# A change to a kernel

A Trainium2 kernel in Tile for eight cores. Each change is traced through the code before it is run; then its result is given, and at the end why.

## The inputs

From the reference program:

~~~python
D_MODEL = 1024
BATCH = 1
SEQ = 1024
DEPTH = 2
N_A = DEPTH // 2
N_B = DEPTH - N_A
HEAD_DIM = 64
N_HEADS = D_MODEL // HEAD_DIM
N_META = 16
BLOCK = 128
PAD = BLOCK - N_META
D_DECAY_LORA = max(32, int(round(1.8 * D_MODEL ** 0.5 / 32)) * 32)
D_AAA_LORA = max(32, int(round(1.8 * D_MODEL ** 0.5 / 32)) * 32)
D_MV_LORA = max(32, int(round(1.3 * D_MODEL ** 0.5 / 32)) * 32)
D_GATE_LORA = max(32, int(round(0.6 * D_MODEL ** 0.8 / 32)) * 32)
D_FF = int(math.ceil(8 * D_MODEL / 3 / 256)) * 256
CONV_WIDTH = 3
GN_EPS = 64e-5
RMS_EPS = 1e-6
kernel_name = "yoco_rwkv7_stickbreaking_hybrid"
~~~

The reference program's inputs, by name, type and shape, before any split over the cores:

~~~text
x: bfloat16 [1, 1024, 1024]
meta_tokens: bfloat16 [16, 1024]
norm_mix_g: bfloat16 [2, 1024]
norm_ffn_g: bfloat16 [2, 1024]
ffn_up: bfloat16 [2, 1024, 5632]
ffn_conv_w: bfloat16 [2, 3, 5632]
ffn_conv_b: bfloat16 [2, 5632]
ffn_down: bfloat16 [2, 2816, 1024]
rw_mix: bfloat16 [1, 6, 1024]
rw_wr: bfloat16 [1, 1024, 1024]
rw_wk: bfloat16 [1, 1024, 1024]
rw_wv: bfloat16 [1, 1024, 1024]
rw_wo: bfloat16 [1, 1024, 1024]
rw_w0: bfloat16 [1, 1024]
rw_w1: bfloat16 [1, 1024, 64]
rw_w2: bfloat16 [1, 64, 1024]
rw_a0: bfloat16 [1, 1024]
rw_a1: bfloat16 [1, 1024, 64]
rw_a2: bfloat16 [1, 64, 1024]
rw_g1: bfloat16 [1, 1024, 160]
rw_g2: bfloat16 [1, 160, 1024]
rw_kk: bfloat16 [1, 1024]
rw_ka: bfloat16 [1, 1024]
rw_rk: bfloat16 [1, 16, 64]
rw_lnx_g: bfloat16 [1, 1024]
rw_lnx_b: bfloat16 [1, 1024]
rw_v0: bfloat16 [0, 1024]
rw_v1: bfloat16 [0, 1024, 32]
rw_v2: bfloat16 [0, 32, 1024]
kv_norm_g: bfloat16 [1024]
sb_wk: bfloat16 [1024, 1024]
sb_wv: bfloat16 [1024, 1024]
sb_wq: bfloat16 [1, 1024, 1024]
sb_wo: bfloat16 [1, 1024, 1024]
final_norm_g: bfloat16 [1024]
~~~

## The kernel

This version passes the check below. Parts that the changes do not touch are left out, as marked.

~~~python
from contextlib import ExitStack
import numpy as np
import concourse.bass as bass
from concourse import mybir
from concourse.kernels.custom_comms.mesh import tile_mesh_alltoall_device, tile_mesh_allgather_device
AF = mybir.ActivationFunctionType
OP = mybir.AluOpType
BF = mybir.dt.bfloat16
HF = mybir.dt.float16
F32 = mybir.dt.float32
G8 = [list(range(8))]
L, D, NM, T, NC_ = 1040, 1024, 16, 130, 8
E0 = T + 4
E1 = T + 2
FF, F2 = 2816, 5632
C = 64
NCH = 17
LP = NCH * C
NPAIR = 9
LN2 = float(np.log(2.0))
GN_EPS, RMS_EPS = 64e-5, 1e-6
def input_shard_spec():
    ax = ("core_a", "core_b", "hbm")
    return {
        "rw_kk": (None, ax),
        "rw_ka": (None, ax),
        "rw_rk": (None, ax, None),
        "rw_lnx_g": (None, ax),
        "rw_lnx_b": (None, ax),
    }
def _consts():
    p = np.arange(128)[:, None]
    c = np.arange(128)[None, :]
    same = (p // 64) == (c // 64)
    ident = (p == c).astype(np.float32)
    lt = (same & (p < c)).astype(np.float32)
    le = (same & (p <= c)).astype(np.float32)
    gt = (same & (p > c)).astype(np.float32)
    bones = same.astype(np.float32)
    i64 = ((p % 64) == np.arange(64)[None, :]).astype(np.float32)
    nst = -(p > c).astype(np.float32)
    nstc = -(p <= c).astype(np.float32)
    am = (p < c).astype(np.float32)
    parts = dict(ident=ident, mask=np.concatenate([lt, le, lt, le, gt], 1), bones=bones, i64=i64, nst=nst, nstc=nstc, am=am)
    offs, cols, o = {}, [], 0
    for k, v in parts.items():
        offs[k] = (o, v.shape[1])
        cols.append(v)
        o += v.shape[1]
    return np.ascontiguousarray(np.concatenate(cols, 1).astype(np.float16)), offs
def kernel(tc, ins, outs):
    nc = tc.nc
    V, A, P, PE = nc.vector, nc.scalar, nc.gpsimd, nc.tensor
# ... lines 54 to 56 left out
    def evac(out, in_):
        flip[0] ^= 1
        if flip[0]:
            A.copy(out, in_)
        else:
            V.tensor_copy(out, in_)
    cnp, coff = _consts()
    cdram = nc.inline_tensor(cnp, name="consts")
    cpool = tc.sbuf_pool(name="cpool", bufs=1)
    wpool = tc.sbuf_pool(name="wpool", bufs=12)
    with cpool as cp, wpool as wp:
        def slab_rows(w2d, k0, n=4, gate=None, gate_fn=None):
            t = wp.tile([128, 4, 1024], BF, name="slab", tag="slab")
            if gate is not None:
                (gate_fn or P.tensor_copy)(t[0:1, 0, 0:1], gate)
            nc.sync.dma_start(out=t[:, 0:n, :], in_=w2d[k0 * 128:(k0 + n) * 128, :].rearrange("(k p) n -> p k n", p=128))
            return t
        def slab_cols(w2d, c0):
            t = wp.tile([128, 8, 512], BF, name="slabc", tag="slab")
            nc.sync.dma_start(out=t[:], in_=w2d[:, c0:c0 + 512].rearrange("(k p) n -> p k n", p=128))
            return t
        def two(w2d, gate=None, gate_fn=None):
            return [slab_rows(w2d, 0, gate=gate, gate_fn=gate_fn), slab_rows(w2d, 4)]
        def ksl(slabs, kt, m):
            return slabs[kt // 4][:, kt % 4, m * 128:(m + 1) * 128]
        cst = cp.tile([128, cnp.shape[1]], HF, name="cst")
        A.dma_start(out=cst[:, 0:128], in_=cdram[:, 0:128])
        A.preload_act_table_set("natural_log_exp_and_others")
        def cc(name):
            o, n = coff[name]
            return cst[:, o:o + n]
        ident = cc("ident")
        identb = cp.tile([128, 128], BF, name="identb")
        V.tensor_copy(identb[:], ident)
        ones = cp.tile([128, 128], BF, name="ones")
        V.memset(ones[:], 1.0)
        mb = cp.tile([128, E0], BF, name="mb")
        V.memset(mb[:], 1.0)
        V.memset(mb[:, 0:2], 0.0)
        epsr = cp.tile([128, 1], F32, name="epsr")
        V.memset(epsr[:], RMS_EPS)
        epsg = cp.tile([128, 1], F32, name="epsg")
        V.memset(epsg[:], GN_EPS)
        bkk = cp.tile([128, 1], F32, name="bkk")
        V.memset(bkk[:], 10.0 * LN2)
        H = cp.tile([128, 8, E0], F32, name="H")
        VT = cp.tile([128, 112], F32, name="VT")
        CV = [cp.tile([128, 4, 44], F32, name=f"CV{i}") for i in range(2)]
        YG = cp.tile([128, 4 + LP], HF, name="YG")
        V.memset(YG[:, 0:4], 0.0)
        rstack = ExitStack()
        rp = rstack.enter_context(tc.sbuf_pool(name="rcv", bufs=1))
        rcv = {}
        for nme in "kvrg":
            rcv[nme] = rp.tile([128, LP], HF, name=f"r_{nme}")
            P.memset(rcv[nme][:, L:LP], 0.0)
        rwa = rp.tile([128, 2, LP], HF, name="r_wa")
        P.memset(rwa[:, :, L:LP], 0.0)
        p1stack = ExitStack()
        p1 = p1stack.enter_context(tc.sbuf_pool(name="p1", bufs=1))
        AR = p1.tile([128, 2, LP], BF, name="AR")
        ARc = AR[:].rearrange("p a (c s) -> p a c s", s=C)
        PP = p1.tile([128, NCH, C + 1], F32, name="PP")
        aF = p1.tile([128, NCH, C], HF, name="aF")
        bt = p1.tile([128, NCH, C], BF, name="bt")
        kt = p1.tile([128, NCH, C], BF, name="kt")
        bh = p1.tile([128, NCH, C], HF, name="bh")
        kh = p1.tile([128, NCH, C], HF, name="kh")
        bvb = p1.tile([128, LP], HF, name="bvb")
        SS = p1.tile([128, NCH + 1, C], HF, name="SS")
        SBD = p1.tile([128, NCH, 128], HF, name="SBD")
        GT = p1.tile([128, NCH, 128], HF, name="GT")
        ch = lambda t: t[:].rearrange("p (c s) -> p c s", s=C)
        fl = lambda t: t[:].rearrange("p c s -> p (c s)")
        by8 = lambda ap: ap[:, 0:L].rearrange("p (r t) -> p r t", r=8)
        rv = {n: ch(rcv[n]) for n in rcv}
        pieces = [(0, 512), (512, 512), (1024, 64)]
        ET = mybir.EngineType
        with tc.sbuf_pool(name="p0", bufs=1) as sp, tc.psum_pool(name="q0", bufs=8) as pp, tc.manual_schedule(engines={ET.PE, ET.Activation, ET.DVE, ET.SP}):
            def bank(dt=F32):
                return pp.tile([128, 512 if dt is F32 else 1024], dt, name="bk", tag="bk")
            xa = sp.tile([128, 1024], BF, name="xa")
            xm = sp.tile([22, 1024], BF, name="xm")
            offx = nc.s_assert_within(pid * T - 20 * s1, 0, 890, skip_runtime_bounds_check_because="core 0 starts at 0, core 7 at 890")
            xin = ins["x"][0]
            vA = sp.tile([64, 128], BF, name="vA")
            vB = sp.tile([37, 128], BF, name="vB")
# ... lines 144 to 148 left out
            w1t = sp.tile([128, 8, 64], BF, name="w1t")
            a1t = sp.tile([128, 8, 64], BF, name="a1t")
            g1t = sp.tile([128, 8, 160], BF, name="g1t")
            w2t = sp.tile([65, 1024], BF, name="w2t")
            a2t = sp.tile([65, 1024], BF, name="a2t")
            g2a = sp.tile([128, 1024], BF, name="g2a")
            g2b = sp.tile([32, 1024], BF, name="g2b")
# ... lines 156 to 162 left out
            wk = two(ins["rw_wk"][0])
            wr = [slab_rows(ins["rw_wr"][0], 0)]
            nc.sync.dma_start(out=cst[:, 128:], in_=cdram[:, 128:])
            wr.append(slab_rows(ins["rw_wr"][0], 4))
            def vec(nm, r0, n):
                nc.sync.dma_start(out=vB[r0:r0 + n, :], in_=ins[nm][:].flatten().rearrange("(r p) -> r p", p=128))
            for i, nm in enumerate(("rw_kk", "rw_ka", "rw_rk", "rw_lnx_g", "rw_lnx_b")):
                vec(nm, 32 + i, 1)
            wv = [slab_rows(ins["rw_wv"][0], 0)]
            for nm, r0, n in (("norm_ffn_g", 0, 16), ("kv_norm_g", 16, 8), ("final_norm_g", 24, 8)):
                vec(nm, r0, n)
            wv.append(slab_rows(ins["rw_wv"][0], 4))
            nc.sync.dma_start(out=g2a[:], in_=ins["rw_g2"][0, 0:128, :])
            nc.sync.dma_start(out=g2b[:], in_=ins["rw_g2"][0, 128:160, :])
            cvr = sp.tile([88, 2, 2, 128], BF, name="cvr")
# ... lines 178 to 189 left out
            vt = sp.tile([128, 64], F32, name="vt")
            vtb = sp.tile([128, 64], BF, name="vtb")
            V.tensor_copy(vt[:], b[:, 0:64])
            V.tensor_copy(vtb[:], b[:, 0:64])
            V.tensor_copy(VT[:, 0:16], vt[:, 0:16])
            sq = sp.tile([128, 1024], BF, name="sq")
            ss = sp.tile([128, 2], F32, name="ss")
            V.memset(ss[:], 1.0)
            A.activation(sq[:], xa[:], AF.Square, accum_out=ss[:, 0:1])
            nm_ = sp.tile([22, 1024], HF, name="nm_")
            V.scalar_tensor_tensor(nm_[:], xm[:], 1.0, xm[:], OP.mult, OP.mult, accum_out=ss[0:22, 1:2])
            rs = sp.tile([128, 2], F32, name="rs")
            A.activation(rs[:], ss[:], AF.Ln, scale=1.0 / D, bias=epsr[:])
            A.activation(rs[:], rs[:], AF.Exp, scale=-0.5)
            na = sp.tile([128, 1024], HF, name="na")
            V.tensor_scalar(na[:], xa[:], rs[:, 0:1], None, OP.mult)
            V.tensor_scalar(nm_[:], xm[:], rs[0:22, 1:2], None, OP.mult)
            def vb(i, n, k=8):
                return vtb[:, i:i + k].unsqueeze(2).to_broadcast([128, k, n])
            xpn = sp.tile([128, 8, 154], HF, name="xpn")
            V.memset(xpn[:, :, 0:4], 0.0)
# ... lines 211 to 213 left out
            for q in range(2):
# ... lines 215 to 217 left out
                if q == 0:
                    V.tensor_tensor(xpn[:, 0:4, 20:148], b[:, 0:512].rearrange("p (k t) -> p k t", k=4), vb(0, 128, 4), OP.mult)
                else:
                    for k in range(4, 8):
                        A.activation(xpn[:, k, 20:148], b[:, (k % 4) * 128:(k % 4 + 1) * 128], AF.Copy, scale=vt[:, k:k + 1])
# ... lines 223 to 226 left out
            ng = sp.tile([128, 8, T], HF, name="ng")
            dx = sp.tile([128, 8, T], HF, name="dx")
            V.tensor_copy(ng[:], xpn[:, :, bass.ds(off + 4, T)])
            V.tensor_tensor(dx[:], xpn[:, :, bass.ds(off + 3, T)], ng[:], OP.subtract)
            def mix_tile():
                return sp.tile([128, 8, T], HF, name="mx", tag="mx", bufs=4)
            def mixed_v(i):
                m = mix_tile()
                for k in range(8):
                    V.scalar_tensor_tensor(m[:, k, :], dx[:, k, :], vt[:, 16 + 8 * i + k:17 + 8 * i + k], ng[:, k, :], OP.mult, OP.add)
                return m
            def mixed_a(i):
                m = mix_tile()
                for k in range(8):
                    A.activation(m[:, k, :], dx[:, k, :], AF.Copy, scale=vt[:, 16 + 8 * i + k:17 + 8 * i + k])
                V.tensor_tensor(m[:], m[:], ng[:], OP.add)
                return m
            def mixed_p(i):
                m = mix_tile()
                P.tensor_tensor(m[:], dx[:], vb(16 + 8 * i, T), OP.mult)
                P.tensor_tensor(m[:], m[:], ng[:], OP.add)
                return m
            sndt = [wp.tile([128, 4096], HF, name="slabh", tag="slab") for _ in range(2)]
            snd = {}
            swa = sndt[0][:, 0:16 * T].rearrange("p (a k t) -> p a k t", k=8, a=2)
            for i, nme in enumerate("krvg"):
                o = 16 * T if i == 0 else (i - 1) * 8 * T
                snd[nme] = sndt[1 if i else 0][:, o:o + 8 * T].rearrange("p (k t) -> p k t", k=8)
            def a2a(nme):
                tile_mesh_alltoall_device(tc, by8(rcv[nme]), snd[nme], replica_groups=G8)
            xg = mixed_p(5)
            xw = mixed_v(1)
# ... lines 259 to 265 left out
            tw = sp.tile([65, T], HF, name="tw")
            ta = sp.tile([65, T], HF, name="ta")
# ... lines 268 to 272 left out
            for ia, (nme, w2, tt, sc) in enumerate((("w", w2t, tw, -0.5 * float(np.exp(-0.5))), ("a", a2t, ta, -0.5))):
                tmp = sp.tile([128, 8, T], F32, name="tmp", bufs=2)
                for g in range(3):
                    m0, n = 3 * g, min(3, 8 - 3 * g)
                    b = bank()
                    for j in range(n):
# ... lines 279 to 288 left out
            tg1 = sp.tile([128, T], HF, name="tg1")
            tg2 = sp.tile([32, T], HF, name="tg2")
            A.activation(tg1[:], b[:, 0:T], AF.Tanh, scale=0.5)
            A.activation(tg2[:], b2[0:32, 0:T], AF.Tanh, scale=0.5)
            A.preload_act_table_set("natural_log_exp_and_others")
            P.tensor_scalar(tg1[:], tg1[:], 0.5, 0.5, OP.mult, OP.add)
            P.tensor_scalar(tg2[:], tg2[:], 0.5, 0.5, OP.mult, OP.add)
            xr = mixed_p(0)
            xv = mixed_v(3)
            def proj(dst, slabs, src, g0=0, g1=3):
                for g in range(g0, g1):
                    m0, n = 3 * g, min(3, 8 - 3 * g)
                    b = bank()
                    for j in range(n):
                        for k in range(8):
                            PE.matmul(b[:, j * T:(j + 1) * T], ksl(slabs, k, m0 + j), src[:, k, :], start=(k == 0), stop=(k == 7))
                    evac(dst[:, m0:m0 + n, :], b[:, 0:n * T].rearrange("p (m t) -> p m t", m=n))
            proj(snd["k"], wk, xk)
            a2a("k")
            xpr = sp.tile([128, 8, 154], BF, name="xpr")
# ... lines 309 to 318 left out
            A.copy(xpr[:, :, 4:20], b2v[:, :, 6:22])
            P.tensor_copy(H[:], xpr[:, :, bass.ds(off, E0)])
            b = bank(BF)
            PE.transpose(b[:, 0:37], vB[:], identb[0:37, 0:37])
            V.tensor_copy(VT[:, 16:53], b[:, 0:37])
            kkv, kav, rkv, lgv, lbv = (VT[:, 48 + i:49 + i] for i in range(5))
            cum = wp.tile([128, 2048], F32, name="slabf", tag="slab")[:, 0:LP]
            Pinv = wp.tile([128, 2048], F32, name="slabf", tag="slab")[:, 0:LP].rearrange("p (c s) -> p c s", s=C)
            rn = wp.tile([128, 2048], F32, name="slabf", tag="slab")[:, 0:LP]
            hb = wp.tile([128, 4096], HF, name="slabh", tag="slab")
# ... lines 329 to 335 left out
            kam = sp.tile([128, 2], F32, name="kam")
# ... lines 337 to 339 left out
            V.tensor_scalar(by8(fl(t1)), by8(rwa[:, 1, :]), kam[:, 0:1], kam[:, 1:2], OP.mult, OP.add)
            proj(snd["r"], wr, xr)
            a2a("r")
            k2 = sp.tile([128, NCH, C], HF, name="k2")
            V.memset(fl(k2)[:, L:LP], 0.0)
            V.tensor_tensor(by8(fl(k2)), by8(rcv["k"]), by8(fl(t1)), OP.mult)
            ksq = bt
            A.activation(fl(ksq), rcv["k"][:], AF.Square, scale=kkv)
            V.tensor_tensor(Ph, Pinv, PP[:, :, C:C + 1].to_broadcast([128, NCH, C]), OP.mult)
            proj(snd["v"], wv, xv, 0, 1)
            for o, n in pieces:
                b = bank()
# ... lines 352 to 356 left out
            V.tensor_tensor(kt[:], k2[:], Pinv, OP.mult)
            proj(snd["v"], wv, xv, 1, 3)
            a2a("v")
            V.scalar_tensor_tensor(kkn.rearrange("p c s -> p (c s)"), rcv["k"][:], kkv, rn, OP.mult, OP.mult)
            V.tensor_tensor(by8(nbf), by8(kknf), by8(rwa[:, 1, :]), OP.mult)
            V.tensor_tensor(aF[:], kkn, PP[:, :, 0:C], OP.mult)
# ... lines 363 to 365 left out
            for g in range(3):
                m0, n = 3 * g, min(3, 8 - 3 * g)
                b = bank()
                for j in range(n):
                    PE.matmul(b[:, j * T:(j + 1) * T], g2a[:, (m0 + j) * 128:(m0 + j + 1) * 128], tg1[:], start=True, stop=False)
                    PE.matmul(b[:, j * T:(j + 1) * T], g2b[:, (m0 + j) * 128:(m0 + j + 1) * 128], tg2[:], start=False, stop=True)
                A.copy(snd["g"][:, m0:m0 + n, :], b[:, 0:n * T].rearrange("p (m t) -> p m t", m=n))
            a2a("g")
            V.tensor_tensor(ARc[:, 1], rv["r"], PP[:, :, 1:C + 1], OP.mult)
# ... lines 375 to 380 left out
            brk = p1.tile([128, 128], HF, name="brk")
            V.tensor_scalar(brk[:], cc("bones"), rkv, None, OP.mult)
            mones = p1.tile([128, 128], HF, name="mones")
            V.tensor_scalar(mones[:], cc("bones"), 1.0 / 64, None, OP.mult)
            wo0 = two(ins["rw_wo"][0], rcv["v"][0:1, 0:1], A.copy)
        with ExitStack():
            np_ = [128] * 8 + [64]
            flat = lambda t: t[:].rearrange("p c s -> p (c s)")
            btf, ktf, bhf, khf, aFf = flat(bt), flat(kt), flat(bh), flat(kh), flat(aF)
            with tc.sbuf_pool(name="p1b", bufs=5) as st, tc.psum_pool(name="q1b", bufs=8) as pp:
                def b1(dt=F32):
                    return pp.tile([128, 512 if dt is F32 else 1024], dt, name="b1", tag="b1")
                def b2(i=None):
                    return [pp.tile([128, 512], F32, name="b2", tag="b1") for _ in range(2)]
                load = {"A": 0.0, "V": 0.0}
                def ev(out, in_, cols):
                    ca, cv = load["A"] + cols * 0.83 + 60, load["V"] + cols * 1.04 + 65
                    if ca <= cv:
                        load["A"] = ca
                        A.copy(out, in_)
                    else:
                        load["V"] = cv
                        V.tensor_copy(out, in_)
# ... lines 404 to 417 left out
                def finish(g, y):
# ... lines 419 to 422 left out
                    y2 = st.tile([128, 512], BF, name="y2", bufs=1)
# ... lines 424 to 427 left out
                    bo = st.tile([128, 512], HF, name="bo", bufs=1)
                    V.tensor_tensor(bo[:, 0:n], bb[:, 0:n], rcv["v"][:, o:o + n], OP.mult)
                    va = b1()
                    PE.matmul(va[:, 0:n], mones[:], y2[:, 0:n], start=True, stop=True)
                    rs2 = st.tile([128, 512], F32, name="rs2", bufs=1)
                    A.activation(rs2[:, 0:n], va[:, 0:n], AF.Ln, bias=epsg[:])
                    rs3 = st.tile([128, 512], HF, name="rs3", bufs=1)
# ... lines 435 to 437 left out
                    V.scalar_tensor_tensor(y[:, 0:n], bo[:, 0:n], lbv, y[:, 0:n], OP.add, OP.add)
                    P.tensor_tensor(YG[:, 4 + o:4 + o + n], y[:, 0:n], rcv["g"][:, o:o + n], OP.mult)
                ys = [None] * 3
                def pair(p):
                    n = np_[p]
# ... lines 443 to 445 left out
                    MK = st.tile([128, 2, 512], HF, name="MK", bufs=8)
                    MA = st.tile([128, 2, 128], HF, name="MA", bufs=4)
# ... lines 448 to 467 left out
                    TM = st.tile([128, 4, 128], HF, name="TM", bufs=8)
                    b = b1(HF)
                    for i, src in enumerate((rcv["v"][:, t0:t0 + n], aFf[:, t0:t0 + n], bhf[:, t0:t0 + n], khf[:, t0:t0 + n])):
                        PE.transpose(b[0:n, i * 128:(i + 1) * 128], src, ident)
                    ev(TM[0:n], b[0:n, 0:512].rearrange("p (a c) -> p a c", a=4), 512)
                    full = n == 128
                    def npev(b, lo, hi):
                        t = st.tile([128, 2, 320], HF, name="NP", bufs=9)
                        if full:
                            for h in range(2):
                                ev(t[:, h, lo:hi], b[h][:, lo:hi], hi - lo)
                        else:
                            for h in range(2):
                                for o in range(lo, 256, 128):
                                    ev(t[0:n, h, o:o + n], b[h][0:n, o:o + n], n)
                                ev(t[0:n, h, 256:320], b[h][0:n, 256:320], 64)
                        return t
                    b = b2()
                    for h in range(2):
# ... lines 487 to 493 left out
                    for it in range(1, 5):
                        b = b2()
                        last = it == 4
                        for h in range(2):
                            Pm, PT, TT = cur[0:n, h, 0:n], cur[0:n, h, 128:128 + n], cur[0:n, h, 256:320]
                            o = 128 if last else 0
                            PE.matmul(b[h][0:n, o:o + n], PT, Pm, start=True, stop=True)
                            if full and not last:
                                PE.matmul(b[h][:, 128:320], Pm, cur[:, h, 128:320], start=True, stop=False, skip_group_check=True)
                            else:
                                if not last:
                                    PE.matmul(b[h][0:n, 128:128 + n], Pm, PT, start=True, stop=True)
                                PE.matmul(b[h][0:n, 256:320], Pm, TT, start=True, stop=False, skip_group_check=True)
                            PE.matmul(b[h][0:n, 256:320], idn, TT, start=False, stop=True, skip_group_check=True)
                        cur = npev(b, 128 if last else 0, 320)
                        yield
                    b = b1()
                    TF = st.tile([128, 2, 128], HF, name="TF", bufs=4)
                    Xv = st.tile([128, 2, 64], HF, name="Xv", bufs=4)
                    UW = st.tile([128, 2, 128], HF, name="UW", bufs=8)
# ... lines 514 to 518 left out
                    for h in range(2):
                        V.tensor_tensor(TF[0:n, h, 0:n].rearrange("p (a t) -> p a t", t=64), b[0:n, 64 * h:64 * h + 64].unsqueeze(1).to_broadcast([n, n // 64, 64]), cc("bones")[0:n, 0:n].rearrange("p (a t) -> p a t", t=64), OP.mult)
                    load["V"] += 400
                    ev(Xv[0:n].rearrange("p h t -> p (h t)"), b[0:n, 128:256], 128)
# ... lines 523 to 545 left out
                    Qt = st.tile([128, 128], HF, name="Qt", bufs=8)
# ... lines 547 to 550 left out
                def post(p, n, nch, TM, UW, Qt, mk):
                    for c in range(2 * p, 2 * p + nch):
                        scan_chunk(c, TM, UW)
                        yield
                    g = 0 if p < 4 else 1 if p < 7 else 2
                    if p in (0, 4, 7):
                        ys[g] = st.tile([128, 512], HF, name="ysb", bufs=3)
# ... lines 558 to 572 left out
                while live or order or done < NPAIR or tail:
                    if order and tick % 2 == 0:
                        live.append(pair(order.pop(0)))
                    tick += 1
                    for gen in list(live):
                        if next(gen, "end") == "end":
                            live.remove(gen)
                    if done in ready and len(tail) < 3:
                        tail.append(ready.pop(done))
                        done += 1
                    for gen in list(tail):
                        if next(gen, "end") == "end":
                            tail.remove(gen)
        p1stack.close()
        rstack.close()
        def a2a_tokens(sp, src_ap, ne, name):
            snd = sp.tile([128, 8, ne], HF, name="snd" + name)
            V.tensor_copy(snd[:], src_ap)
            r = sp.tile([128, 8, ne], HF, name="rcv" + name)
            tile_mesh_alltoall_device(tc, r[:], snd[:], replica_groups=G8)
            return r
        def windows(buf, start, ne):
            a = buf[:, start:start + ne].unsqueeze(1).to_broadcast([128, 8, ne])
            return bass.AP(a.tensor, a.offset, [a.ap[0], [T, 8], [1, ne]])
        def add_proj(sp, bank, slabs, src, hv, ne):
            for g in range(3):
                m0, n = 3 * g, min(3, 8 - 3 * g)
                b = bank()
                for j in range(n):
                    for k in range(8):
                        PE.matmul(b[:, j * ne:(j + 1) * ne], ksl(slabs, k, m0 + j), src[:, k, :], start=(k == 0), stop=(k == 7))
                V.tensor_tensor(hv[:, m0:m0 + n, :], hv[:, m0:m0 + n, :], b[:, 0:n * ne].rearrange("p (m t) -> p m t", m=n), OP.add)
        def rstd(sp, bank, hv, ne, warm=0):
            b = bank()
            sq = sp.tile([128, 8, E0], BF, name="sqn")
            for k0, k1 in ((0, 3), (3, 6), (6, 8)):
                A.activation(sq[:, k0:k1, 0:ne], hv[:, k0:k1, :], AF.Square)
                for k in range(k0, k1):
                    PE.matmul(b[:, 0:ne], ones[:], sq[:, k, 0:ne], start=(k == 0), stop=(k == 7))
            wb = bank()
            for _ in range(warm):
                PE.matmul(wb[:, 0:3 * ne], ones[:], sq[:, 0:3, 0:ne], start=True, stop=True)
            r = sp.tile([128, E0], F32, name="rstd")
            A.activation(r[:, 0:ne], b[:, 0:ne], AF.Ln, scale=1.0 / D, bias=epsr[:])
            A.activation(r[:, 0:ne], r[:, 0:ne], AF.Exp, scale=-0.5)
            return r
        def normed(out, hv, r, gi, ne):
            for k in range(8):
                V.scalar_tensor_tensor(out[:, k, :], hv[:, k, :], VT[:, gi + k:gi + k + 1], r[:, 0:ne], OP.mult, OP.mult)
        fw = {}
        def ffn_loads(lay):
            up, dn = ins["ffn_up"][lay], ins["ffn_down"][lay]
            cb, dsl = {}, {}
            for i in (0, 5, 6, "d0", 1, 7, "d1", 2, 8, "d2", 3, 9, "d3", 4, 10, "d4", "d5"):
                if isinstance(i, int):
                    cb[i] = slab_cols(up, 512 * i)
                else:
                    j = int(i[1])
                    dsl[j] = slab_rows(dn, 4 * j, min(4, 22 - 4 * j))
            fw[lay] = cb, dsl
        def ffn(lay, hv, ne, mask, extra=None):
            no = ne - 2
            if lay == 0:
                ffn_loads(0)
            cb, dsl = fw[lay]
            if extra is not None:
                extra()
            with tc.sbuf_pool(name="ff", bufs=1) as sp, tc.psum_pool(name="fq", bufs=5) as pp:
                def bank():
                    return pp.tile([128, 512], F32, name="bk", tag="bk")
                r = rstd(sp, bank, hv, ne, 5)
                A.preload_act_table_set("silu_and_others")
                if mask is not None:
                    V.tensor_tensor(r[:, 0:ne], r[:, 0:ne], mask, OP.mult)
                hn = sp.tile([128, 8, ne], HF, name="hn")
                normed(hn, hv, r, 16 + 8 * lay, ne)
                act = sp.tile([128, 22, no], HF, name="act")
                acc = [pp.tile([128, 512], F32, name=f"acc{i}", bufs=1) for i in range(3)]
                w = CV[lay]
                pre = {}
                early = (0, 22, 1, 23)
                for m in early:
                    pre[m] = bank()
                for k in range(8):
                    for m in early:
                        PE.matmul(pre[m][:, 0:ne], cb[m // 4][:, k, (m % 4) * 128:(m % 4) * 128 + 128], hn[:, k, :], start=(k == 0), stop=(k == 7))
                def conv(m):
                    b = pre[m] if m in pre else bank()
                    for k in range(0 if m not in pre else 8, 8):
                        PE.matmul(b[:, 0:ne], cb[m // 4][:, k, (m % 4) * 128:(m % 4) * 128 + 128], hn[:, k, :], start=(k == 0), stop=(k == 7))
                    t = sp.tile([128, no], F32, name="cv", bufs=6)
                    A.activation(t[:], b[:, 2:ne], AF.Identity, scale=w[:, 2, m:m + 1], bias=w[:, 3, m:m + 1])
                    V.scalar_tensor_tensor(t[:], b[:, 1:ne - 1], w[:, 1, m:m + 1], t[:], OP.mult, OP.add)
                    V.scalar_tensor_tensor(t[:], b[:, 0:no], w[:, 0, m:m + 1], t[:], OP.mult, OP.add)
                    return t
                for i in range(22):
                    tg = conv(i)
                    tv = conv(22 + i)
                    sg = sp.tile([128, no], F32, name="sg", bufs=4)
                    A.activation(sg[:], tg[:], AF.Silu)
                    V.tensor_tensor(act[:, i, :], sg[:], tv[:], OP.mult)
                    for m in range(8):
                        PE.matmul(acc[m // 3][:, (m % 3) * no:(m % 3) * no + no], dsl[i // 4][:, i % 4, m * 128:(m + 1) * 128], act[:, i, :], start=(i == 0 and m % 3 == 0), stop=(i == 21), skip_group_check=True)
                ho = hv[:, :, 2:ne]
                for g in range(3):
                    n = min(3, 8 - 3 * g)
                    V.tensor_tensor(ho[:, 3 * g:3 * g + n, :], ho[:, 3 * g:3 * g + n, :], acc[g][:, 0:n * no].rearrange("p (m t) -> p m t", m=n), OP.add)
            return ho
        with tc.sbuf_pool(name="w0", bufs=1) as sp, tc.psum_pool(name="w0q", bufs=4) as pp:
            bank = lambda: pp.tile([128, 512], F32, name="bk", tag="bk")
            yr = a2a_tokens(sp, windows(YG, 0, E0), E0, "y")
            add_proj(sp, bank, wo0, yr, H, E0)
        rstack = ExitStack()
        rp = rstack.enter_context(tc.sbuf_pool(name="rcv1", bufs=1))
        rcv = {n: rp.tile([128, L], HF, name=f"r1_{n}") for n in "kvq"}
        OG = rp.tile([128, 2 + L], HF, name="OG")
        V.memset(OG[:, 0:2], 0.0)
        wstack = ExitStack()
        wp2 = wstack.enter_context(tc.sbuf_pool(name="wpool2", bufs=1))
        wsb = {}
        def load_qkv():
            for n, w in (("k", ins["sb_wk"]), ("q", ins["sb_wq"][0]), ("v", ins["sb_wv"])):
                wsb[n] = []
                for i in range(2):
                    t = wp2.tile([128, 4, 1024], BF, name=f"w2_{n}{i}")
                    nc.sync.dma_start(out=t[:], in_=w[i * 512:(i + 1) * 512, :].rearrange("(k p) n -> p k n", p=128))
                    wsb[n].append(t)
        h2 = ffn(0, H, E0, None, load_qkv)
        wo1 = two(ins["sb_wo"][0])
        ffn_loads(1)
        with tc.sbuf_pool(name="qk", bufs=1) as sp, tc.psum_pool(name="qkp", bufs=4) as pp:
            bank = lambda: pp.tile([128, 512], F32, name="bk", tag="bk")
            ho = h2[:, :, 2:E1]
            r = rstd(sp, bank, ho, T, 5)
            xkv = sp.tile([128, 8, T], HF, name="xkv")
            xq = sp.tile([128, 8, T], HF, name="xq")
            normed(xkv, ho, r, 32, T)
            normed(xq, ho, r, 8, T)
            for nme, src in (("k", xkv), ("q", xq), ("v", xkv)):
                dst = sp.tile([128, 8, T], HF, name="s1" + nme)
                for g in range(3):
                    m0, n = 3 * g, min(3, 8 - 3 * g)
                    b = bank()
                    for j in range(n):
                        for k in range(8):
                            PE.matmul(b[:, j * T:(j + 1) * T], ksl(wsb[nme], k, m0 + j), src[:, k, :], start=(k == 0), stop=(k == 7))
                    bv = b[:, 0:n * T].rearrange("p (m t) -> p m t", m=n)
                    if nme == "q":
                        A.mul(dst[:, m0:m0 + n, :], bv, 0.125)
                    else:
                        evac(dst[:, m0:m0 + n, :], bv)
                tile_mesh_alltoall_device(tc, rcv[nme][:].rearrange("p (r t) -> p r t", r=8), dst[:], replica_groups=G8)
        wstack.close()
        groups = [(0, 384), (384, 384), (768, 272)]
        with tc.sbuf_pool(name="at", bufs=1) as sp, tc.psum_pool(name="atq", bufs=3) as pp:
            vtok = sp.tile([128, 9, 128], HF, name="vtok")
            for g in range(2):
                ks = range(8 * g, min(9, 8 * g + 8))
                b = pp.tile([128, 1024], HF, name="O", bufs=2)
                for k in ks:
                    n = min(128, L - 128 * k)
                    PE.transpose(b[0:n, (k % 8) * 128:(k % 8) * 128 + 128], rcv["v"][:, 128 * k:128 * k + n], ident)
                n = 128 if g == 0 else 16
                V.tensor_copy(vtok[0:n, ks[0]:ks[-1] + 1, :], b[0:n, 0:128 * len(ks)].rearrange("p (k c) -> p k c", c=128))
            am2 = cc("am").unsqueeze(1).to_broadcast([128, 2, 128])
            units = {}
            for q0, qn in groups:
                for kb in range((q0 + qn - 1) // 128, -1, -1):
                    kn = min(128, L - 128 * kb)
                    qs = max(q0, 128 * kb)
                    n = q0 + qn - qs
                    diag = 128 * kb >= q0
                    dn_ = min(128, n)
                    z = pp.tile([128, 2, 512], F32, name="z2")
                    for h in range(2):
                        hs = slice(64 * h, 64 * h + 64)
                        PE.matmul(z[0:kn, h, 0:n], rcv["k"][hs, 128 * kb:128 * kb + kn], rcv["q"][hs, qs:qs + n], start=True, stop=True)
                    s32 = sp.tile([128, 2, 384], F32, name="s32", bufs=3)
                    A.activation(s32[0:kn, :, 0:n], z[0:kn, :, 0:n], AF.Softplus)
                    ls = sp.tile([128, 2, n], HF, name=f"ls{q0}_{kb}")
                    sb_ = sp.tile([128, 2, n], HF, name=f"sb{q0}_{kb}")
                    V.tensor_tensor(ls[0:kn], z[0:kn, :, 0:n], s32[0:kn, :, 0:n], OP.subtract)
                    if diag:
                        P.tensor_tensor(sb_[0:kn, :, 0:dn_], s32[0:kn, :, 0:dn_], am2[0:kn, :, 0:dn_], OP.mult)
                        if n > dn_:
                            P.tensor_copy(sb_[0:kn, :, dn_:n], s32[0:kn, :, dn_:n])
                    else:
                        P.tensor_copy(sb_[0:kn], s32[0:kn, :, 0:n])
                    units[q0, kb] = (kn, qs, n, diag, dn_, ls, sb_)
            state = []
            for q0, qn in groups:
                state.append(dict(q0=q0, qn=qn, kbs=list(range((q0 + qn - 1) // 128, -1, -1)), first=True))
            def step(sd):
                q0, qn = sd["q0"], sd["qn"]
                if sd["first"]:
                    sd["D"] = pp.tile([128, 2, 512], F32, name="z2")
                    sd["O"] = pp.tile([128, 512], F32, name="O", bufs=2)
                kb = sd["kbs"].pop(0)
                kn, qs, n, diag, dn_, ls, sb_ = units[q0, kb]
                Dt, O = sd["D"], sd["O"]
                c0 = qs - q0
                for h in range(2):
                    PE.matmul(Dt[:, h, c0:qn], cc("nst")[0:kn, :], sb_[0:kn, h, :], start=sd["first"], stop=True, skip_group_check=True)
                e = sp.tile([128, 2, 384], F32, name="e", bufs=3)
                V.tensor_tensor(e[0:kn, :, 0:n], Dt[0:kn, :, c0:qn], ls[0:kn], OP.add)
                if kb > 0:
                    for h in range(2):
                        PE.matmul(Dt[:, h, c0:qn], cc("nstc")[0:kn, :], sb_[0:kn, h, :], start=False, stop=True, skip_group_check=True)
                wt = sp.tile([128, 2, 384], HF, name="wt", bufs=3)
                A.activation(wt[0:kn, :, 0:n], e[0:kn, :, 0:n], AF.Exp)
                if diag:
                    P.tensor_tensor(wt[0:kn, :, 0:dn_], wt[0:kn, :, 0:dn_], am2[0:kn, :, 0:dn_], OP.mult)
                for h in range(2):
                    hs = slice(64 * h, 64 * h + 64)
                    PE.matmul(O[hs, c0:qn], vtok[0:kn, kb, hs], wt[0:kn, h, 0:n], start=sd["first"], stop=True, skip_group_check=True)
                sd["first"] = False
                if not sd["kbs"]:
                    evac(OG[:, 2 + q0:2 + q0 + qn], O[:, 0:qn])
                    return False
                return True
            live = [state[2], state[1]]
            rest = [state[0]]
            while live:
                nl = []
                for sd in live:
                    if step(sd):
                        nl.append(sd)
                    elif rest:
                        nl.append(rest.pop(0))
                live = nl
        with tc.sbuf_pool(name="w1", bufs=1) as sp, tc.psum_pool(name="w1q", bufs=4) as pp:
            bank = lambda: pp.tile([128, 512], F32, name="bk", tag="bk")
            orr = a2a_tokens(sp, windows(OG, 0, E1), E1, "o")
            add_proj(sp, bank, wo1, orr, h2, E1)
        rstack.close()
        mb1 = cp.tile([128, E1], BF, name="mb1")
        V.tensor_copy(mb1[:], mb[:, bass.ds(2 * s1, E1)])
        h4 = ffn(1, h2, E1, mb1[:])
        with tc.sbuf_pool(name="fin", bufs=1) as sp, tc.psum_pool(name="finq", bufs=4) as pp:
            bank = lambda dt=F32: pp.tile([128, 512 if dt is F32 else 1024], dt, name="bk", tag="bk")
            r = rstd(sp, bank, h4, T)
            fn = sp.tile([128, 8, T], BF, name="fn")
            normed(fn, h4, r, 40, T)
            om = sp.tile([128, 1024], BF, name="om")
            o2 = sp.tile([2, 1024], BF, name="o2")
            b, b2 = bank(BF), bank(BF)
            for k in range(8):
                PE.transpose(b[:, k * 128:(k + 1) * 128], fn[:, k, 0:128], identb[:])
                PE.transpose(b2[0:2, k * 128:(k + 1) * 128], fn[:, k, 128:130], identb[:])
            V.tensor_copy(om[:], b[:])
            A.copy(o2[:], b2[0:2, :])
            ga = sp.tile([128, 8, 1024], BF, name="ga")
            g2_ = sp.tile([2, 8, 1024], BF, name="g2_")
            tile_mesh_allgather_device(tc, ga[:], om[:], "R p f -> S p R f", replica_groups=G8)
            tile_mesh_allgather_device(tc, g2_[:], o2[:], "R p f -> S p R f", replica_groups=G8)
            out = outs[0][0]
            nc.sync.dma_start(out=out[0:112, :], in_=ga[16:128, 0, :])
            for r_ in range(1, 8):
                (nc.sync if r_ % 2 else A).dma_start(out=out[130 * r_ - 16:130 * r_ + 112, :], in_=ga[:, r_, :])
            for r_ in range(8):
                (nc.sync if r_ % 2 else A).dma_start(out=out[130 * r_ + 112:130 * r_ + 114, :], in_=g2_[:, r_, :])
~~~

## The check

Each version is built for the chip and then run in the instruction-level simulator with its race detector on. The run must end, and the outputs must be finite and agree with the reference within bounds. A version can fail by a data race, a semaphore race, a deadlock, NaN or inf, wrong values, a read of memory that it has not written, or a refusal by the build. The simulator fills memory that was never written with NaN and refuses most reads of bytes that still belong to an earlier tile. Tile gives a tile its slot at its first write; tiles of one tag take their slots in the order in which the code first writes them, while other ready work may be reordered; a deadlock over slots is found when the kernel is built.

## Change 1, to the kernel above

~~~diff
--- before.py
+++ after.py
@@ -71,8 +71,10 @@
                 (gate_fn or P.tensor_copy)(t[0:1, 0, 0:1], gate)
             nc.sync.dma_start(out=t[:, 0:n, :], in_=w2d[k0 * 128:(k0 + n) * 128, :].rearrange("(k p) n -> p k n", p=128))
             return t
-        def slab_cols(w2d, c0):
+        def slab_cols(w2d, c0, gate=None):
             t = wp.tile([128, 8, 512], BF, name="slabc", tag="slab")
+            if gate is not None:
+                P.tensor_copy(t[0:1, 0, 0:1], gate)
             nc.sync.dma_start(out=t[:], in_=w2d[:, c0:c0 + 512].rearrange("(k p) n -> p k n", p=128))
             return t
         def two(w2d, gate=None, gate_fn=None):
@@ -585,9 +587,12 @@
                             tail.remove(gen)
         p1stack.close()
         rstack.close()
-        def a2a_tokens(sp, src_ap, ne, name):
+        def a2a_tokens(sp, bank, src_ap, ne, name):
             snd = sp.tile([128, 8, ne], HF, name="snd" + name)
             V.tensor_copy(snd[:], src_ap)
+            wb = bank()
+            for _ in range(9):
+                PE.matmul(wb[:, 0:3 * ne], ones[:], snd[:, 0:3, :], start=True, stop=True)
             r = sp.tile([128, 8, ne], HF, name="rcv" + name)
             tile_mesh_alltoall_device(tc, r[:], snd[:], replica_groups=G8)
             return r
@@ -616,19 +621,25 @@
             A.activation(r[:, 0:ne], b[:, 0:ne], AF.Ln, scale=1.0 / D, bias=epsr[:])
             A.activation(r[:, 0:ne], r[:, 0:ne], AF.Exp, scale=-0.5)
             return r
-        def normed(out, hv, r, gi, ne):
+        def prescaled(sp, hv, gi, ne, name):
+            t = sp.tile([128, 8, ne], F32, name=name)
             for k in range(8):
-                V.scalar_tensor_tensor(out[:, k, :], hv[:, k, :], VT[:, gi + k:gi + k + 1], r[:, 0:ne], OP.mult, OP.mult)
+                V.tensor_scalar(t[:, k, :], hv[:, k, :], VT[:, gi + k:gi + k + 1], None, OP.mult)
+            return t
+        def normed(out, hg, r, ne):
+            for k in (0, 2, 4, 6):
+                V.tensor_tensor(out[:, k:k + 2, :], hg[:, k:k + 2, :], r[:, 0:ne].unsqueeze(1).to_broadcast([128, 2, ne]), OP.mult)
         fw = {}
-        def ffn_loads(lay):
+        def ffn_loads(lay, gate=None, free=0):
             up, dn = ins["ffn_up"][lay], ins["ffn_down"][lay]
             cb, dsl = {}, {}
-            for i in (0, 5, 6, "d0", 1, 7, "d1", 2, 8, "d2", 3, 9, "d3", 4, 10, "d4", "d5"):
+            for n, i in enumerate((0, 5, 6, "d0", 1, 7, "d1", 2, 8, "d2", 3, 9, "d3", 4, 10, "d4", "d5")):
+                gt = gate if n >= free else None
                 if isinstance(i, int):
-                    cb[i] = slab_cols(up, 512 * i)
+                    cb[i] = slab_cols(up, 512 * i, gt)
                 else:
                     j = int(i[1])
-                    dsl[j] = slab_rows(dn, 4 * j, min(4, 22 - 4 * j))
+                    dsl[j] = slab_rows(dn, 4 * j, min(4, 22 - 4 * j), gate=gt)
             fw[lay] = cb, dsl
         def ffn(lay, hv, ne, mask, extra=None):
             no = ne - 2
@@ -640,12 +651,14 @@
             with tc.sbuf_pool(name="ff", bufs=1) as sp, tc.psum_pool(name="fq", bufs=5) as pp:
                 def bank():
                     return pp.tile([128, 512], F32, name="bk", tag="bk")
-                r = rstd(sp, bank, hv, ne, 5)
-                A.preload_act_table_set("silu_and_others")
+                hg = prescaled(sp, hv, 16 + 8 * lay, ne, "hg")
+                with tc.manual_schedule(engines={mybir.EngineType.Activation}):
+                    r = rstd(sp, bank, hv, ne, 5)
+                    A.preload_act_table_set("silu_and_others")
                 if mask is not None:
                     V.tensor_tensor(r[:, 0:ne], r[:, 0:ne], mask, OP.mult)
                 hn = sp.tile([128, 8, ne], HF, name="hn")
-                normed(hn, hv, r, 16 + 8 * lay, ne)
+                normed(hn, hg, r, ne)
                 act = sp.tile([128, 22, no], HF, name="act")
                 acc = [pp.tile([128, 512], F32, name=f"acc{i}", bufs=1) for i in range(3)]
                 w = CV[lay]
@@ -680,7 +693,7 @@
             return ho
         with tc.sbuf_pool(name="w0", bufs=1) as sp, tc.psum_pool(name="w0q", bufs=4) as pp:
             bank = lambda: pp.tile([128, 512], F32, name="bk", tag="bk")
-            yr = a2a_tokens(sp, windows(YG, 0, E0), E0, "y")
+            yr = a2a_tokens(sp, bank, windows(YG, 0, E0), E0, "y")
             add_proj(sp, bank, wo0, yr, H, E0)
         rstack = ExitStack()
         rp = rstack.enter_context(tc.sbuf_pool(name="rcv1", bufs=1))
@@ -695,19 +708,22 @@
                 wsb[n] = []
                 for i in range(2):
                     t = wp2.tile([128, 4, 1024], BF, name=f"w2_{n}{i}")
+                    P.tensor_copy(t[0:1, 0, 0:1], H[0:1, 7, 0:1])
                     nc.sync.dma_start(out=t[:], in_=w[i * 512:(i + 1) * 512, :].rearrange("(k p) n -> p k n", p=128))
                     wsb[n].append(t)
         h2 = ffn(0, H, E0, None, load_qkv)
         wo1 = two(ins["sb_wo"][0])
-        ffn_loads(1)
+        ffn_loads(1, rcv["v"][0:1, 0:1], 4)
         with tc.sbuf_pool(name="qk", bufs=1) as sp, tc.psum_pool(name="qkp", bufs=4) as pp:
             bank = lambda: pp.tile([128, 512], F32, name="bk", tag="bk")
             ho = h2[:, :, 2:E1]
+            hgk = prescaled(sp, ho, 32, T, "hgk")
+            hgq = prescaled(sp, ho, 8, T, "hgq")
             r = rstd(sp, bank, ho, T, 5)
             xkv = sp.tile([128, 8, T], HF, name="xkv")
             xq = sp.tile([128, 8, T], HF, name="xq")
-            normed(xkv, ho, r, 32, T)
-            normed(xq, ho, r, 8, T)
+            normed(xkv, hgk, r, T)
+            normed(xq, hgq, r, T)
             for nme, src in (("k", xkv), ("q", xq), ("v", xkv)):
                 dst = sp.tile([128, 8, T], HF, name="s1" + nme)
                 for g in range(3):
@@ -802,7 +818,7 @@
                 live = nl
         with tc.sbuf_pool(name="w1", bufs=1) as sp, tc.psum_pool(name="w1q", bufs=4) as pp:
             bank = lambda: pp.tile([128, 512], F32, name="bk", tag="bk")
-            orr = a2a_tokens(sp, windows(OG, 0, E1), E1, "o")
+            orr = a2a_tokens(sp, bank, windows(OG, 0, E1), E1, "o")
             add_proj(sp, bank, wo1, orr, h2, E1)
         rstack.close()
         mb1 = cp.tile([128, E1], BF, name="mb1")
@@ -810,9 +826,10 @@
         h4 = ffn(1, h2, E1, mb1[:])
         with tc.sbuf_pool(name="fin", bufs=1) as sp, tc.psum_pool(name="finq", bufs=4) as pp:
             bank = lambda dt=F32: pp.tile([128, 512 if dt is F32 else 1024], dt, name="bk", tag="bk")
+            hgf = prescaled(sp, h4, 40, T, "hgf")
             r = rstd(sp, bank, h4, T)
             fn = sp.tile([128, 8, T], BF, name="fn")
-            normed(fn, h4, r, 40, T)
+            normed(fn, hgf, r, T)
             om = sp.tile([128, 1024], BF, name="om")
             o2 = sp.tile([2, 1024], BF, name="o2")
             b, b2 = bank(BF), bank(BF)
~~~

### Trace

1. The diff, hunk by hunk.
 - `slab_cols` gains `gate`: a GpSimd one-element copy into a "slab" tile before its DMA.
 - `a2a_tokens` gains `bank`: one more PSUM "bk" tile `wb` and nine matmuls from `snd`.
 - `prescaled` is new: an fp32 tile [128, 8, ne] of `hv * VT[...]`. `normed` now multiplies that tile by `r`, two k-rows at a time.
 - `ffn_loads` gains `gate` and `free`; loads numbered `n >= free` are gated.
 - `ffn` adds `hg` and puts `rstd` and the table preload under a manual schedule of Activation.
 - w0 and w1 pass `bank` to `a2a_tokens`.
 - `load_qkv` writes one element of each `w2_*` tile from `H[0:1, 7, 0:1]` before the DMA.
 - `ffn_loads(1, rcv["v"][0:1, 0:1], 4)` replaces `ffn_loads(1)`.
 - The qk and fin sections use `hgk`, `hgq`, `hgf`.

2. `slab_cols` gate. `P.tensor_copy(t[0:1, 0, 0:1], gate)` writes SBUF, and the DMA then writes all of `t`. Both touch the same tile, so Tile orders the second write after the first. The gated element never survives into a weight. The form is legal as long as `gate` is in SBUF; the Trainium skill's PSUM page says that GpSimd cannot access PSUM. `H` and `rcv["v"]` are both SBUF tiles. What `gate` holds when it is read is a separate question, left to step 8.

3. Warm matmuls in `a2a_tokens`. For ne = E0 = 134 the output is `wb[:, 0:402]`, and for E1 = 132 it is 396; both are under 512 fp32 columns, one bank. `ones` is BF and `snd` is HF, two 16-bit operands, the mix that `ksl(...)` weights with HF `src` already have. `snd` is fully written by `V.tensor_copy(snd[:], src_ap)` before. Each matmul has start=True and stop=True, so each overwrites, and nobody reads `wb`. Pool w0q has four "bk" buffers: `wb` takes one and the three groups of `add_proj` take the other three. w1q is the same. No bank is shared by two live tiles.

4. `prescaled` and `normed`. Old: `hv * VT * r`. New: `t = hv * VT` in fp32, then `t * r`. At k = 0, k = 4 and k = 7 the index `VT[:, gi + k:gi + k + 1]` is the same as before; gi is 16 + 8*lay, 32, 8 and 40 at the same call places. `for k in (0, 2, 4, 6)` covers rows 0-1, 2-3, 4-5 and 6-7, all eight. `r[:, 0:ne].unsqueeze(1).to_broadcast([128, 2, ne])` has the shape of `hg[:, k:k + 2, :]`. Both inputs are SBUF fp32 from partition 0, so no two quadrants are mixed. The product is equal but for fp32 rounding. For layer 1 the mask multiplies `r` before `normed`, and zero columns stay zero. Does `hg` hold an old `hv`? It is computed after w0's or w1's `add_proj` and `hv` is next written at the end of `ffn`, so it is current.

5. The manual schedule of Activation in `ffn`. Inside it Activation runs, in code order, three Squares, Ln, Exp and the preload of the Silu set. The Ln waits for the PE matmuls on `sq`, which wait for the Squares in front of it. No Activation instruction waits on a later one: `b` and `wb` need only free banks of five in fq, and the first user of these is `rstd` itself. There is no cycle in these lines.

6. Space. The largest moment is ffn(0): wpool 12 x 8 KiB = 96 KiB, wpool2 6 x 8 KiB = 48 KiB, rcv1 about 8.1 KiB, cpool about 12 KiB, and the ff pool with `hg` (8 x 134 x 4 = 4288 bytes) about 20 KiB. About 184 KiB stands against about 208 KiB usable. The qk section adds two tiles of 4160 bytes and has a small pool. It fits.

7. `load_qkv` gate. `extra()` is called inside `ffn(0, H, ...)`, after w0's `add_proj(..., H, E0)`. `H[0:1, 7, 0:1]` was written by `P.tensor_copy(H[:], ...)` and updated by group 2 of `add_proj` (m0 = 6, rows 6 and 7). So the read has a writer ahead of it in the code, and the later write of `ho` only starts at column 2. fp32 to BF on one element is a plain copy. It closes.

8. `ffn_loads(1, rcv["v"][0:1, 0:1], 4)`: which `rcv`, and who has written it? After `rstack.close()` the name is rebound: `rcv = {n: rp.tile([128, L], HF, name=f"r1_{n}") for n in "kvq"}`. So the gate is `r1_v`, a new tile of pool rcv1. Writers of `r1_v`: the only one is `tile_mesh_alltoall_device(tc, rcv[nme][:]..., dst[:], ...)` with nme = "v", the third trip of the loop in the qk section. No memset covers it; `V.memset(OG[:, 0:2], 0.0)` is of another tile.
 The order in the code is `h2 = ffn(0, ...)`, `wo1 = two(...)`, `ffn_loads(1, ...)`, and only then `with tc.sbuf_pool(name="qk", ...)`.

9. Running the loads by hand. n = 0, 1, 2, 3 (0, 5, 6, "d0") have `gt = None`. n = 4 (i = 1) has `gt = gate`: `slab_cols` emits `P.tensor_copy(t[0:1, 0, 0:1], gate)`, a read of `r1_v`. n = 6 ("d1") goes through `slab_rows(..., gate=gt)` with `P.tensor_copy`, the same read. n = 16 ("d5") is the last. That makes 13 reads of `r1_v`, all traced before any write of it.

10. Can Tile turn the read into a wait for the later all-to-all? Dependencies are taken from the access history as instructions are traced: a read depends on earlier writes. Here there is none, so the later all-to-all write becomes a write after read and must wait for the copies, the opposite of the intended gate. Contrast `wo0 = two(ins["rw_wo"][0], rcv["v"][0:1, 0:1], A.copy)`, where `a2a("v")` stands earlier in the code.
 A tile has its slot from its first write, and `r1_v` has none at this read. If the build gives an address anyway, rcv1 lies in space that p1, rcv or later pools have used, or in memory still NaN; either way the bytes were not written for `r1_v`. That the DMA overwrites the element later does not remove the read.

11. Fin and w1: `hgf` reads `h4`, written at the end of `ffn(1, ...)`; `OG` is filled by the attention groups before w1's `a2a_tokens`. Nothing further is found there. The omitted lines touch none of these tiles.

12. Weighing. Steps 2 to 7 and 11 close. Step 9 leaves a read of a tile that no instruction has written at that point, on every schedule, since the write is ordered after it. The copied value is overwritten before use, so wrong numbers or NaN in the outputs are not the expected form. A build that rejects the read for lack of a slot is a lesser possibility. The forecast is a failure by reading unwritten memory.

Verdict before the run: it reads memory that it has not written, or goes out of bounds (chance of passing: 4 in 100).

### Result

The version deadlocked.

~~~text
concourse.bass_interp.DeadlockException: Deadlock detected!
Tile slabc_3147 (needed by I-3148, InstTensorCopy from kernel.py::77) is waiting for a slot of tag 'slab' of pool 'wpool' (bufs=12); all of that tag's slots are held by slab_3117, slab_3119, slab_3127, slab_3135, slab_3144, slabc_3121, slabc_3123, slabc_3125, slabc_3129, slabc_3132, slabc_3138, slabc_3141.
Tile z2_3507 (needed by I-3508, InstMatmult from kernel.py::765) is waiting for a slot of tag 'z2' (without tag= or offset=, a tile's tag is its name) of pool 'atq' (bufs=3); all of that tag's slots are held by z2_3478, z2_3487, z2_3497.
If the tiles on a line above must be live at the same time, raise bufs= for their tag or give some of them another tag.
Core 0, ins I-3149, InstDMACopy from kernel.py::78 deadlocked waiting for instruction I-3148, InstTensorCopy from kernel.py::77 to complete in instruction I-3149
Core 0, ins I-3151, InstTensorCopy from kernel.py::77 deadlocked waiting for instruction I-3148, InstTensorCopy from kernel.py::77 to start in instruction I-3151
Core 0, ins I-3152, InstDMACopy from kernel.py::78 deadlocked waiting for instruction I-3151, InstTensorCopy from kernel.py::77 to complete in instruction I-3152
Core 0, ins I-3154, InstTensorCopy from kernel.py::71 deadlocked waiting for instruction I-3151, InstTensorCopy from kernel.py::77 to start in instruction I-3154
Core 0, ins I-3155, InstDMACopy from kernel.py::72 deadlocked waiting for instruction I-3154, InstTensorCopy from kernel.py::71 to complete in instruction I-3155
Core 0, ins I-3155, InstDMACopy from kernel.py::72 deadlocked waiting for instruction I-3151, InstTensorCopy from kernel.py::77 to start in instruction I-3155
Core 0, ins I-3157, InstTensorCopy from kernel.py::77 deadlocked waiting for instruction I-3154, InstTensorCopy from kernel.py::71 to start in instruction I-3157
Core 0, ins I-3158, InstDMACopy from kernel.py::78 deadlocked waiting for instruction I-3154, Inst
~~~

## Trying a fix

Line 77's I-3148 needs a thirteenth slab, slabc_3147. The twelve held are wo1's two and ffn_loads(1)'s first ten, needed until w1 and ffn(1). As step 10 noted, the gates read r1_v before its all-to-all, so that write waits for all 13 copies, I-3148 included; attention needs r1_v to reach w1. The cycle comes from the ffn_loads(1, ...) line. z2_3507, the fourth z2, is likely held up behind the same exchange. The message is cut.
The gate must follow the v exchange. Moving it alone leaves copies n >= 12 reading r1_v while they wait for slabs that ffn(1) frees, and ffn(1)'s pool likely reuses r1_v's space. So only n = 4 to 9 may carry it; later loads already wait for slabs until w1.

~~~diff
--- before.py
+++ after.py
@@ -635,5 +635,5 @@
             cb, dsl = {}, {}
             for n, i in enumerate((0, 5, 6, "d0", 1, 7, "d1", 2, 8, "d2", 3, 9, "d3", 4, 10, "d4", "d5")):
-                gt = gate if n >= free else None
+                gt = gate if free <= n < 10 else None
                 if isinstance(i, int):
                     cb[i] = slab_cols(up, 512 * i, gt)
@@ -714,5 +714,4 @@
         h2 = ffn(0, H, E0, None, load_qkv)
         wo1 = two(ins["sb_wo"][0])
-        ffn_loads(1, rcv["v"][0:1, 0:1], 4)
         with tc.sbuf_pool(name="qk", bufs=1) as sp, tc.psum_pool(name="qkp", bufs=4) as pp:
             bank = lambda: pp.tile([128, 512], F32, name="bk", tag="bk")
@@ -739,4 +738,5 @@
                         evac(dst[:, m0:m0 + n, :], bv)
                 tile_mesh_alltoall_device(tc, rcv[nme][:].rearrange("p (r t) -> p r t", r=8), dst[:], replica_groups=G8)
+            ffn_loads(1, rcv["v"][0:1, 0:1], 4)
         wstack.close()
         groups = [(0, 384), (384, 384), (768, 272)]
~~~

The six gated copies now read r1_v after its writer. Two wo1 slabs and ten loads make twelve, so every gated tile gets a slot once ffn(0) ends. Loads 10 to 16 only wait for slabs, as in the passing kernel, and hold no r1_v. No space is added. The remaining risks are the order of GpSimd work around the exchange and a fault in the load_qkv gate or the manual schedule that the deadlock hid. Chance of passing: 83 in 100.

The patched version passed the check.

The run confirms that the patched lines remove the deadlock and pass the check; nothing was run on a chip. The move and the bound `n < 10` were not tested apart. "So only n = 4 to 9 may carry it" is too strong: by its own argument wo1's two slabs serve n = 10 and 11. The patch cures the fault. It gives up the gates on loads 10 to 16 and places the four ungated loads after the exchanges in the code.

## Why change 1 failed

The rules are Tile's: a tile gets its slot at its first write, and a write follows the reads traced before it. Attention reaches `rcv["v"]` through `vtok`, and w1 needs `OG`, so wo1's slabs cannot return first. Before the change the first write of the load n = 10 was a DMA on `nc.sync` that read nothing of `rcv["v"]`, so the all-to-all waited for no load.

On a chip. The build stops while the instructions are being ordered, so no program exists and nothing reaches a chip.

The trace in hindsight. Step 2 closed the gate with "Tile orders the second write after the first" and never asked whether the copy could get its slot. Step 6 used "wpool 12 x 8 KiB" as bytes only. Its "largest moment is ffn(0)" is also false: the printed tiles of p0 with p1, rcv, cpool and wpool come to more than 200 KiB, though the change adds nothing there. Its "small pool" for the qk section is false as well: the tiles of qk come to about 21,400 bytes, more than the about 20,200 of ff, though both still fit. Step 9 counted 13 gated reads but did not set 2 + 17 slabs against 12 slots.

Step 10 had half the cycle: the all-to-all "must wait for the copies". It assumed that the copies could run and went on to the unwritten read. Following wo1 → `OG` → `vtok` → `rcv["v"]` back to those copies would have shown the deadlock.

Step 12 forecast a failure by the unwritten read, but the build stops earlier, so no run shows how that read would be judged. The patched version does not have it: its gated loads stand after the all-to-all.

To carry over. When a prefetch into a slot-limited tag gains a gating write that reads another tile, count the slots up to the first load that must wait, and trace what frees one. Check that the write of the gate's source is not both held back by the gating read and needed for that release.
